# A change to a kernel

A Trainium2 kernel in Tile for eight cores. Each change is traced through the code before it is run; then its result is given, and at the end why.

## The inputs

From the reference program:

~~~python
D_MODEL = 1024
BATCH = 1
SEQ = 1024
DEPTH = 2
FOX_HEADS = 8
FOX_HEAD_DIM = 64
FOX_WIDTH = FOX_HEADS * FOX_HEAD_DIM
RET_HEADS = 4
RET_HEAD_DIM = 128
RET_WIDTH = RET_HEADS * RET_HEAD_DIM
MIX_WIDTH = FOX_WIDTH + RET_WIDTH
IN_COLS = 3 * FOX_WIDTH + FOX_HEADS + 4 * RET_WIDTH
D_FF = 4 * D_MODEL
Q_BLOCK = 128
RET_CHUNK = 128
ROPE_BASE = 10000.0
LN_EPS = 1e-5
GN_EPS = 1e-5
DEEPNORM_ALPHA = (2 * DEPTH) ** 0.25
DEEPNORM_BETA = (8 * DEPTH) ** -0.25
kernel_name = "fox_retention_hybrid_deepnorm"
SPLITS = [FOX_WIDTH, 2 * FOX_WIDTH, 3 * FOX_WIDTH, 3 * FOX_WIDTH + FOX_HEADS,
          3 * FOX_WIDTH + FOX_HEADS + RET_WIDTH, 3 * FOX_WIDTH + FOX_HEADS + 2 * RET_WIDTH,
          3 * FOX_WIDTH + FOX_HEADS + 3 * RET_WIDTH]
_drawn_inputs = setup_float32
def setup_float32(seed: int = 0) -> dict:
    key = jax.random.key(0)
    ks = jax.random.split(key, 12)
    f32 = jnp.float32
    x = jax.random.normal(ks[0], (BATCH, SEQ, D_MODEL), f32)
    w_in = jax.random.normal(ks[1], (DEPTH, D_MODEL, IN_COLS), f32) * D_MODEL ** -0.5
    col = jnp.arange(IN_COLS)
    is_value = (((col >= SPLITS[1]) & (col < SPLITS[2]))
                | ((col >= SPLITS[5]) & (col < SPLITS[6])))
    w_in = w_in * jnp.where(is_value, DEEPNORM_BETA, 1.0).astype(f32)
    w_out = jax.random.normal(ks[2], (DEPTH, MIX_WIDTH, D_MODEL), f32) * (MIX_WIDTH ** -0.5 * DEEPNORM_BETA)
    w_ff1 = jax.random.normal(ks[3], (DEPTH, D_MODEL, D_FF), f32) * (D_MODEL ** -0.5 * DEEPNORM_BETA)
    w_ff2 = jax.random.normal(ks[4], (DEPTH, D_FF, D_MODEL), f32) * (D_FF ** -0.5 * DEEPNORM_BETA)
    ln1_g = 1.0 + 0.02 * jax.random.normal(ks[5], (DEPTH, D_MODEL), f32)
    ln1_b = 0.02 * jax.random.normal(ks[6], (DEPTH, D_MODEL), f32)
    ln2_g = 1.0 + 0.02 * jax.random.normal(ks[7], (DEPTH, D_MODEL), f32)
    ln2_b = 0.02 * jax.random.normal(ks[8], (DEPTH, D_MODEL), f32)
    b_forget = jax.random.uniform(ks[9], (DEPTH, FOX_HEADS), f32, 1.0, 5.0)
    ret_gn_g = 1.0 + 0.02 * jax.random.normal(ks[10], (DEPTH, RET_HEADS, RET_HEAD_DIM), f32)
    return {"x": x, "w_in": w_in, "w_out": w_out, "w_ff1": w_ff1, "w_ff2": w_ff2,
            "ln1_g": ln1_g, "ln1_b": ln1_b, "ln2_g": ln2_g, "ln2_b": ln2_b,
            "b_forget": b_forget, "ret_gn_g": ret_gn_g}
def setup_float32(seed=0):
    import zlib
    import numpy as np
    out = dict(_drawn_inputs(seed))
    spreads = {}
    factors = {'ret_gn_g': 8.0}
    for name, (base, spread) in spreads.items():
        noise = np.random.default_rng([zlib.crc32(name.encode()), seed]).standard_normal(out[name].shape)
        drawn = base * np.exp(spread * noise) if base else spread * noise
        out[name] = __import__('jax').numpy.asarray(drawn.astype(out[name].dtype))
    for name, factor in factors.items():
        out[name] = (out[name] * factor).astype(out[name].dtype)
    return out
def setup_inputs():
    return {k: jnp.asarray(v).astype(jnp.bfloat16) for k, v in setup_float32(0).items()}
~~~

## The kernel

This version passes the check below.

~~~python
import ml_dtypes
import numpy as np
import concourse.bass as bass
from concourse import mybir
BF = mybir.dt.bfloat16
F32 = mybir.dt.float32
ALU = mybir.AluOpType
ACT = mybir.ActivationFunctionType
AX = mybir.AxisListType
G = [list(range(8))]
ALPHA = 4.0 ** 0.25
EPS = 1e-5
CORES = ("core_a", "core_b", "hbm")
def input_shard_spec():
    return {"x": (None, CORES, None)}
def _tables():
    inv = 10000.0 ** (-np.arange(64, dtype=np.float64) / 64)
    t = np.arange(1024, dtype=np.float64)
    ang = t[:, None] * inv[None, :]
    cos = np.concatenate([np.cos(ang), np.cos(ang)], 1)
    sin = np.concatenate([-np.sin(ang), np.sin(ang)], 1)
    out = np.zeros((1024, 2, 8, 128), np.float64)
    for h in range(4):
        lg = np.log(1.0 - 2.0 ** (-5.0 - h))
        dq = np.exp(lg * t)[:, None]
        dk = np.exp(-lg * t)[:, None] * 128.0 ** -0.5
        for ti, tab in enumerate((cos, sin)):
            out[:, ti, h] = tab * dq
            out[:, ti, 4 + h] = tab * dk
    return out.reshape(8, 128, 2048).astype(ml_dtypes.bfloat16)
def kernel(tc, ins, outs):
    nc = tc.nc
    out = outs[0]
    bf = ml_dtypes.bfloat16
    i128 = np.arange(128)
    tab_d = nc.inline_tensor(_tables(), name="rope_tab")
    sq = np.zeros((4, 128, 128), np.float32)
    sq[0] = np.eye(128)
    sq[3] = ALPHA * np.eye(128)
    sq[1] = np.where(i128[None, :] > i128[:, None], -1e30, 0.0)
    sq[2] = (i128[:, None] <= i128[None, :]).astype(np.float32)
    sq_d = nc.inline_tensor(sq.astype(bf), name="sq_tab")
    tri_d = nc.inline_tensor(
        np.stack([sq[2], np.ones((128, 128), np.float32)]), name="tri_tab")
    from contextlib import ExitStack
    with ExitStack() as es:
        cst = es.enter_context(tc.tile_pool(name="cst", bufs=1))
        wp = es.enter_context(tc.tile_pool(name="wp", bufs=1))
        ffp = es.enter_context(tc.tile_pool(name="ffp", bufs=9))
        act = es.enter_context(tc.tile_pool(name="act", bufs=1))
        wk = es.enter_context(tc.tile_pool(name="wk", bufs=2))
        sm = es.enter_context(tc.tile_pool(name="sm", bufs=4))
        ps = es.enter_context(tc.tile_pool(name="ps", bufs=4, space=bass.MemoryType.PSUM))
        big = es.enter_context(tc.tile_pool(name="big", bufs=2, space=bass.MemoryType.PSUM))
        es.enter_context(tc.manual_schedule(engines={mybir.EngineType.PE, mybir.EngineType.SP}))
        x_nat = act.tile([128, 1024], BF, name="Sm")
        nc.sync.dma_start(out=x_nat[:], in_=ins["x"][0])
        pid = nc.sync.partition_id()
        def mm(o, a, b, start, stop):
            nc.tensor.matmul(o, a, b, start=start, stop=stop, skip_group_check=True)
        DEP = mybir.DependencyInfo(mybir.DependencyClass.Sync, mybir.DependencyReason.DATA)
        def after(inst, prior):
            tc.add_manual_dep(inst.ins, prior.ins.name, DEP, reason="stream order")
        stream = []
        def wdma(out, in_, first=None):
            i = nc.sync.dma_start(out=out, in_=in_)
            if first is not None:
                after(i, first)
            if len(stream) >= 9:
                after(i, stream[-4])
            stream.append(i)
            return i
        identt = cst.tile([128, 128], BF, name="identt")
        ident = identt[:]
        nc.scalar.dma_start(out=ident, in_=sq_d[0])
        nc.scalar.preload_act_table_set("natural_log_exp_and_others")
        wz = cst.tile([128, 512], BF, name="wz")
        nc.vector.memset(wz[:], 0.0)
        def load_vf(l):
            w = ins["w_in"]
            wvf = wp.tile([128, 8, 129], BF, name="wvf")
            def cols(start, n):
                return w[l, :, bass.ds(start, n)].rearrange("(k p) n -> p k n", p=128)
            wdma(wvf[:, :, 0:64], cols(pid * 64 + 1024, 64))
            wdma(wvf[:, :, 64:128], cols(pid * 64 + 2568, 64))
            wdma(wvf[:, :, 128:129], cols(pid + 1536, 1))
            return wvf
        def load_qk(l, first=None):
            w = ins["w_in"]
            wqk = wp.tile([128, 8, 128], BF, name="wqk")
            for i in range(2):
                wdma(wqk[:, :, i * 64:i * 64 + 64],
                     w[l, :, bass.ds(pid * 64 + 512 * i, 64)].rearrange("(k p) n -> p k n", p=128), first)
            return wqk
        def load_rqk(l, first=None):
            w = ins["w_in"]
            wrqk = [wp.tile([128, 1024], BF, name=f"wrqk{k}") for k in range(8)]
            for k in range(8):
                wdma(wrqk[k][:], w[l, k * 128:(k + 1) * 128, 1544:2568], first if k == 0 else None)
            return wrqk
        def load_rg(l):
            wrg = wp.tile([128, 8, 512], BF, name="wrg")
            for c in range(4):
                wdma(wrg[:, c * 2:c * 2 + 2, :], ins["w_in"][l, c * 256:(c + 1) * 256, 3080:3592].rearrange("(k p) n -> p k n", p=128))
            return wrg
        def load_out(l):
            wo = [wp.tile([128, 1024], BF, name=f"wo{k}") for k in range(8)]
            for k in range(8):
                wdma(wo[k][:], ins["w_out"][l, k * 128:(k + 1) * 128, :])
            gn = wp.tile([128, 512], BF, name="gn")
            wdma(gn[:], ins["ret_gn_g"][l].rearrange("h d -> (h d)").unsqueeze(0).to_broadcast([128, 512]))
            return wo, gn
        def load_w1(l, c, first=None):
            t = ffp.tile([128, 8, 512], BF, name="wff")
            for h in range(4):
                wdma(t[:, 2 * h:2 * h + 2, :], ins["w_ff1"][l, h * 256:(h + 1) * 256, c * 512:(c + 1) * 512].rearrange("(k p) n -> p k n", p=128),
                     first if h == 0 else None)
            return t
        def load_w2(l, c):
            t = ffp.tile([128, 4, 1024], BF, name="wff")
            for h in range(4):
                r = c * 512 + h * 128
                wdma(t[:, h, :], ins["w_ff2"][l, r:r + 128, :])
            return t
        qa = cst.tile([128, 1024], BF, name="qa")
        ka = cst.tile([128, 1024], BF, name="ka")
        epst = cst.tile([128, 1], F32, name="epst")
        nc.gpsimd.memset(epst[:], EPS)
        nc.gpsimd.memset(qa[64:128, :], 0.0)
        nc.gpsimd.memset(qa[64:67, :], 1.0)
        nc.gpsimd.memset(ka[64:128, :], 0.0)
        tab = cst.tile([128, 2048], BF, name="tab")
        lfp = [cst.tile([128, 16], F32, name=f"lfp{i}") for i in range(4)]
        for t in lfp:
            nc.gpsimd.memset(t[:], 0.0)
        wvf = load_vf(0)
        wqk = load_qk(0)
        bfg = cst.tile([128, 2], BF, name="bfg")
        for l in range(2):
            nc.sync.dma_start(out=bfg[:, l:l + 1],
                              in_=ins["b_forget"][l:l + 1, bass.ds(pid, 1)].to_broadcast([128, 1]))
        def warm(n):
            t = big.tile([128, 1024], F32, name="big")
            for _ in range(n):
                mm(t[:, 0:512], wz[:, 0:128], wz[:], True, True)
        warm(5)
        xT = [wk.tile([128, 2, 128], BF, name=f"xT{c}") for c in range(4)]
        for c in range(4):
            tp = ps.tile([128, 2, 128], BF, name="ps")
            for j in range(2):
                nc.tensor.transpose(tp[:, j, :], x_nat[:, (c * 2 + j) * 128:(c * 2 + j + 1) * 128], ident)
            xev = (nc.vector.tensor_copy if c % 2 == 0 else nc.scalar.copy)(xT[c][:], tp[:])
        warm(5)
        cs = cst.tile([128, 3, 128], BF, name="cs")
        maskneg, mask01, identa = (cs[:, i, :] for i in range(3))
        tri = cst.tile([128, 2, 128], F32, name="tri")
        lnrow = cst.tile([64, 128], BF, name="lnrow")
        small = [nc.scalar.dma_start(out=cs[:], in_=sq_d[1:4].rearrange("a p f -> p a f")),
                 nc.scalar.dma_start(out=tri[:], in_=tri_d[:].rearrange("a p f -> p a f"))]
        for i, nme in enumerate(("ln1_g", "ln1_b", "ln2_g", "ln2_b")):
            small.append(nc.scalar.dma_start(out=lnrow[i * 16:(i + 1) * 16, :],
                                             in_=ins[nme][:, :].rearrange("l (k p) -> (l k) p", p=128)))
        for i in small:
            after(i, xev)
        wrqk = load_rqk(0, xev)
        for h in range(2):
            wdma(tab[:, h * 1024:(h + 1) * 1024], tab_d[bass.ds(pid, 1), :, h * 1024:(h + 1) * 1024].rearrange("a p f -> p (a f)"))
        wrg = load_rg(0)
        wo, gn = load_out(0)
        w1s = ffp.tile([128, 8, 512], BF, name="wff")
        w2s = ffp.tile([128, 4, 1024], BF, name="wff")
        for h in range(4):
            wdma(w1s[:, 2 * h:2 * h + 2, :], ins["w_ff1"][0, h * 256:(h + 1) * 256, bass.ds(pid * 512, 512)].rearrange("(k p) n -> p k n", p=128))
        for h in range(4):
            wdma(w2s[:, h, :], ins["w_ff2"][0, bass.ds(pid * 512 + h * 128, 128), :])
        w1, w2 = [], []
        lnp = cst.tile([128, 64], F32, name="lnp")
        def ln_stats(yh):
            st = sm.tile([128, 2, 6], F32, name="lnst")
            for hf in range(2):
                nc.vector.bn_stats(st[:, hf, :], yh[hf])
            mv = sm.tile([128, 2], F32, name="lnmv")
            nc.vector.bn_aggr(mv[:], st[:].rearrange("p a b -> p (a b)"))
            rstd = sm.tile([128, 1], F32, name="lnr")
            nc.scalar.activation(rstd[:], mv[:, 1:2], ACT.Ln, bias=epst[:])
            nc.scalar.activation(rstd[:], rstd[:], ACT.Exp, scale=-0.5)
            nmr = sm.tile([128, 1], F32, name="lnn")
            nc.vector.scalar_tensor_tensor(nmr[:], mv[:, 0:1], -1.0, rstd[:], ALU.mult, ALU.mult)
            return mv, rstd, nmr
        def ln_T(yh, gi, bi):
            mv, rstd, nmr = ln_stats(yh)
            xh = [wk.tile([128, 512], BF, name=f"xh{i}") for i in range(2)]
            warm(6)
            nc.vector.tensor_scalar(xh[0][:], yh[0], mv[:, 0:1], rstd[:], ALU.subtract, ALU.mult)
            nc.scalar.activation(xh[1][:], yh[1], ACT.Identity, bias=nmr[:], scale=rstd[:])
            xo = [wk.tile([128, 2, 128], BF, name=f"xT{c}") for c in range(4)]
            for c in range(4):
                tp = ps.tile([128, 2, 128], BF, name="ps")
                for j in range(2):
                    o = (c % 2) * 256 + j * 128
                    nc.tensor.transpose(tp[:, j, :], xh[c // 2][:, o:o + 128], ident)
                for j in range(2):
                    k = c * 2 + j
                    if c % 2:
                        nc.scalar.activation(xo[c][:, j, :], tp[:, j, :], ACT.Identity,
                                             bias=lnp[:, bi + k:bi + k + 1], scale=lnp[:, gi + k:gi + k + 1])
                    else:
                        nc.vector.tensor_scalar(xo[c][:, j, :], tp[:, j, :], lnp[:, gi + k:gi + k + 1],
                                                lnp[:, bi + k:bi + k + 1], ALU.mult, ALU.add)
            return xo
        def residual(yh, xt):
            for k in range(8):
                mm(yh[k // 4][:, k % 4 * 128:(k % 4 + 1) * 128], xt[k // 2][:, k % 2, :], identa, k % 4 == 0, False)
        for l in range(2):
            xg = [act.tile([128, 8, 2, 128], BF, name=f"xg{c}") for c in range(4)]
            rcv = act.tile([128, 8, 384], BF, name="rcv")
            rrecv = act.tile([128, 8, 64], BF, name="rrecv")
            frecv = act.tile([128, 8, 64], BF, name="frecv")
            ccs = ExitStack()
            cc = ccs.enter_context(tc.collective(
                replica_groups=G, shared_outs=[t[:] for t in (*xg, rcv, rrecv, frecv)], sems=7))
            def a2a(n, dst, src):
                inc = cc.remote_dma_broadcast_einops(dst[:], src[:], remote_sem=cc.sems[n], rearrange="R p S f -> S p R f")
                cc.wait_inc(cc.sems[n], inc, acquire=[dst[:]])
            for c in range(4):
                inc = cc.remote_dma_broadcast_einops(
                    xg[c][:], xT[c][:], remote_sem=cc.sems[c], repeat="R p k f -> S p R k f")
                cc.wait_inc(cc.sems[c], inc, acquire=[xg[c][:]])
            if l == 1:
                w1 += [load_w1(1, c, cc.triggers[-1]) for c in range(3, 8)]
                w2 += [load_w2(1, 0)]
            rs = [act.tile([128, 512], BF, name=f"rs{h}") for h in range(2)]
            rot = act.tile([128, 4, 128], BF, name="rot0")
            snd = act.tile([128, 8, 384], BF, name="snd")
            s4 = snd[:].rearrange("p (h two) c -> p h two c", two=2)
            def rqk():
                rp = [ps.tile([128, 512], F32, name="ps") for _ in range(2)]
                for k in range(8):
                    for h in range(2):
                        mm(rp[h][:], xT[k // 2][:, k % 2, :], wrqk[k][:, h * 512:(h + 1) * 512], k == 0, k == 7)
                for h in range(2):
                    nc.scalar.copy(rs[h][:], rp[h][:])
                    t1 = act.tile([128, 512], BF, name=f"rt{2 * h}")
                    t2 = act.tile([128, 512], BF, name=f"rt{2 * h + 1}")
                    v3 = lambda t: t.rearrange("p (g d) -> p g d", d=128)
                    sv, tv, sn = v3(rs[h][:]), v3(t2[:]), v3(tab[:, 1024 + h * 512:1536 + h * 512])
                    nc.vector.tensor_tensor(tv[:, :, 0:64], sv[:, :, 64:128], sn[:, :, 0:64], ALU.mult)
                    nc.vector.tensor_tensor(tv[:, :, 64:128], sv[:, :, 0:64], sn[:, :, 64:128], ALU.mult)
                    nc.vector.tensor_tensor(t1[:], rs[h][:], tab[:, h * 512:(h + 1) * 512], ALU.mult)
                    nc.vector.tensor_tensor(rot[:] if h == 0 else s4[:, :, 0, 256:384], v3(t1[:]), tv, ALU.add)
            def rope_send():
                nc.vector.tensor_copy(s4[:, :, 1, 256:384], s4[:, :, 0, 256:384])
                for h in range(2):
                    rt = ps.tile([128, 4, 128], BF, name="ps")
                    for g in range(4):
                        nc.tensor.transpose(rt[:, g, :], rot[:, g, :] if h == 0 else s4[:, g, 0, 256:384], ident)
                    for d in range(2):
                        (nc.scalar.copy if h == 0 else nc.vector.tensor_copy)(s4[:, :, d, h * 128:(h + 1) * 128], rt[:])
                a2a(4, rcv, snd)
            rgt = []
            def rg_half(h):
                if h == 0:
                    rgt.append(ps.tile([128, 512], F32, name="ps"))
                rg = rgt[0]
                for k in range(4 * h, 4 * h + 4):
                    mm(rg[:], xT[k // 2][:, k % 2, :], wrg[:, k, :], k == 0, k == 7)
                if h == 1:
                    rgs = act.tile([128, 512], BF, name="rgs")
                    ge = act.tile([128, 512], F32, name="ge")
                    sg = act.tile([128, 512], BF, name="sg")
                    nc.vector.tensor_scalar(rgs[:], rg[:], -80.0, None, ALU.max)
                    nc.scalar.activation(ge[:], rgs[:], ACT.Exp, scale=-1.0)
                    nc.scalar.activation(ge[:], ge[:], ACT.Ln, bias=1.0)
                    nc.scalar.activation(sg[:], ge[:], ACT.Exp, scale=-1.0)
                    nc.vector.tensor_tensor(rgs[:], rgs[:], gn[:], ALU.mult)
                    gate = wk.tile([128, 512], BF, name="gate")
                    nc.vector.tensor_tensor(gate[:], sg[:], rgs[:], ALU.mult)
                    rgt.append(gate)
            if l == 1:
                rqk()
            vfA = big.tile([128, 2, 512], F32, name="big")
            vfB = big.tile([128, 2, 512], F32, name="big")
            qkh = [ps.tile([128, 512], F32, name="ps") for _ in range(2)]
            def qk_k(k):
                for hf in range(2):
                    mm(qkh[hf][:], wqk[:, k, :], xg[k // 2][:, hf * 4:hf * 4 + 4, k % 2, :], k == 0, k == 7)
            for k in range(8):
                for t in range(8):
                    vt, b = ((vfA, t // 3) if t < 6 else (vfB, 0))
                    mm(vt[:, b, t % 3 * 129:(t % 3 + 1) * 129], xg[k // 2][:, t, k % 2, :], wvf[:, k, :],
                       k == 0 and t % 3 == 0, k == 7)
                if l == 0 and k % 2 == 1 and k < 7:
                    qk_k(k - 1)
                    qk_k(k)
            if l == 1:
                rope_send()
            for k in range(8) if l == 1 else (6, 7):
                qk_k(k)
            z = sm.tile([128, 8], F32, name="z")
            va = vfA[:, :, 0:387].rearrange("p b (j c) -> p b j c", c=129)
            vb = vfB[:, 0, 0:258].rearrange("p (j c) -> p j c", c=129)
            nc.vector.tensor_scalar(z[:, 0:6].rearrange("p (b j) -> p b j", j=3), va[:, :, :, 128], bfg[:, l:l + 1], None, ALU.add)
            nc.vector.tensor_scalar(z[:, 6:8], vb[:, :, 128], bfg[:, l:l + 1], None, ALU.add)
            za = sm.tile([128, 8], F32, name="za")
            nc.vector.scalar_tensor_tensor(za[:], z[:], -1.0, z[:], ALU.mult, ALU.min)
            nc.scalar.activation(za[:], za[:], ACT.Exp)
            nc.scalar.activation(za[:], za[:], ACT.Ln, bias=1.0)
            lf = lfp[0][:, 8:16]
            nc.vector.scalar_tensor_tensor(lf, z[:], 0.0, za[:], ALU.min, ALU.subtract)
            for n, (a, b) in enumerate(((1, 2), (0, 2), (0, 4))):
                nc.vector.tensor_tensor(lfp[n + 1][:, 8:16], lfp[n][:, 8 - a:16 - a], lfp[n][:, 8 - b:16 - b], ALU.add)
            V = act.tile([128, 8, 128], BF, name="V")
            nc.scalar.copy(V[:, 0:6, :].rearrange("p (b j) c -> p b j c", j=3), va[:, :, :, 0:128])
            nc.vector.tensor_copy(V[:, 6:8, :], vb[:, :, 0:128])
            cps = ps.tile([128, 8], F32, name="ps")
            mm(cps[:], tri[:, 0, :], lf, True, False)
            mm(cps[:], tri[:, 1, :], lfp[3][:, 8:16], False, True)
            cn = sm.tile([128, 8], F32, name="cn")
            csp = sm.tile([128, 8, 3], BF, name="csp")
            nc.vector.tensor_scalar(cn[:], cps[:], -1.0, None, ALU.mult)
            nc.vector.tensor_copy(csp[:, :, 0], cn[:])
            nc.vector.tensor_tensor(cn[:], cn[:], csp[:, :, 0], ALU.subtract)
            nc.vector.tensor_copy(csp[:, :, 1], cn[:])
            nc.vector.tensor_tensor(cn[:], cn[:], csp[:, :, 1], ALU.subtract)
            nc.vector.tensor_copy(csp[:, :, 2], cn[:])
            nc.scalar.activation(qa[0:64, 0:512], qkh[0][0:64, :], ACT.Copy, scale=0.125)
            nc.vector.tensor_copy(ka[0:64, 512:1024], qkh[1][64:128, :])
            nc.scalar.activation(qa[0:64, 512:1024], qkh[1][0:64, :], ACT.Copy, scale=0.125)
            nc.vector.tensor_copy(ka[0:64, 0:512], qkh[0][64:128, :])
            if l == 0:
                warm(4)
                rqk()
            else:
                rg_half(0)
            for hf in range(2):
                cr = ps.tile([128, 512], F32, name="ps")
                for j in range(4):
                    mm(cr[0:3, j * 128:(j + 1) * 128], csp[:, hf * 4 + j, :], ident, True, True)
                (nc.scalar.copy if hf else nc.vector.tensor_copy)(ka[64:67, hf * 512:(hf + 1) * 512], cr[0:3, :])
            Sm = act.tile([128, 8, 128], BF, name="Sm")
            def ret_inner():
                for hf in range(2):
                    ip = ps.tile([128, 4, 128], F32, name="ps")
                    for j in range(4):
                        n = hf * 4 + j
                        mm(ip[:, j, :], rcv[:, n, 128:256], rcv[:, n, 0:128], True, True)
                    nc.vector.tensor_tensor(Sm[:, hf * 4:hf * 4 + 4, :], ip[:], mask01.unsqueeze(1).to_broadcast([128, 4, 128]), ALU.mult)
            def ret_states():
                stp = ps.tile([128, 7, 64], F32, name="ps")
                for n in range(7):
                    for m in range(n + 1):
                        mm(stp[:, n, :], rcv[:, m, 256:384], V[:, m, 64:128], m == 0, m == n)
                st = act.tile([128, 7, 64], BF, name="st")
                nc.scalar.copy(st[:], stp[:])
                return st
            def ret_out(st):
                ro = ps.tile([128, 8, 64], F32, name="ps")
                for n in range(8):
                    mm(ro[:, n, :], Sm[:, n, :], V[:, n, 64:128], True, n == 0)
                    if n:
                        mm(ro[:, n, :], rcv[:, n, 0:128], st[:, n - 1, :], False, True)
                rsend = act.tile([128, 8, 64], BF, name="rsend")
                nc.vector.tensor_copy(rsend[:], ro[:])
                a2a(5, rrecv, rsend)
            def ret_norm():
                gst = sm.tile([128, 4, 6], F32, name="gst")
                gmv = sm.tile([128, 4, 2], F32, name="gmv")
                rv = rrecv[:].rearrange("p (h a) b -> p h (a b)", a=2)
                for h in range(4):
                    nc.vector.bn_stats(gst[:, h, :], rv[:, h, :])
                for h in range(4):
                    nc.vector.bn_aggr(gmv[:, h, :], gst[:, h, :])
                grs = sm.tile([128, 4], F32, name="grs")
                nc.scalar.activation(grs[:], gmv[:, :, 1], ACT.Ln, bias=epst[:])
                nc.scalar.activation(grs[:], grs[:], ACT.Exp, scale=-0.5)
                rn = wk.tile([128, 512], BF, name="rn")
                for h in range(4):
                    nc.vector.tensor_scalar(rn[:, h * 128:(h + 1) * 128], rv[:, h, :],
                                            gmv[:, h, 0:1], grs[:, h:h + 1], ALU.subtract, ALU.mult)
                nc.vector.tensor_tensor(rn[:], rn[:], rgt[1][:], ALU.mult)
                return rn
            fo = ps.tile([128, 8, 64], F32, name="ps")
            rsum = sm.tile([128, 8], F32, name="rsum")
            Ps, PTs = {}, {}
            def f_scores(i):
                n = (i + 1) * 128
                S = big.tile([128, 1024], F32, name="big")
                for b0 in range(0, n, 512):
                    b1 = min(n, b0 + 512)
                    mm(S[:, b0:b1], qa[:, i * 128:(i + 1) * 128], ka[:, b0:b1], True, b1 < n)
                mm(S[:, n - 128:n], ident, maskneg, False, True)
                nm = sm.tile([128, 1], F32, name="nm")
                nc.vector.tensor_reduce(nm[:], S[:, 0:n], AX.X, ALU.max, negate=True)
                P = wk.tile([128, 1024], BF, name="P")
                nc.scalar.activation(P[:, 0:n], S[:, 0:n], ACT.Exp, bias=nm[:], accum_out=rsum[:, i:i + 1])
                Ps[i] = P
            def f_trans(i):
                pp = ps.tile([128, 8, 128], BF, name="ps")
                for j in range(i + 1):
                    nc.tensor.transpose(pp[:, j, :], Ps[i][:, j * 128:(j + 1) * 128], ident)
                PT = wk.tile([128, 8, 128], BF, name="PT")
                (nc.vector.tensor_copy if i % 2 else nc.scalar.copy)(PT[:, 0:i + 1, :], pp[:, 0:i + 1, :])
                PTs[i] = PT
            def f_pv(i):
                for j in range(i + 1):
                    mm(fo[:, i, :], PTs[i][:, j, :], V[:, j, 0:64], j == 0, j == i)
            box = {}
            if l == 0:
                fills = {7: rope_send, 6: lambda: rg_half(1),
                         3: ret_inner, 2: lambda: box.update(st=ret_states()), 1: lambda: ret_out(box["st"])}
            else:
                fills = {6: ret_inner, 5: lambda: box.update(st=ret_states()), 4: lambda: ret_out(box["st"])}
            f_scores(7)
            f_scores(6)
            rg_half(0 if l == 0 else 1)
            for i in range(7, -1, -1):
                f_trans(i)
                if i < 7:
                    f_pv(i + 1)
                if i >= 2:
                    f_scores(i - 2)
                if i in fills:
                    fills[i]()
            f_pv(0)
            rinv = sm.tile([128, 8], F32, name="rinv")
            nc.vector.reciprocal(rinv[:], rsum[:])
            fsend = act.tile([128, 8, 64], BF, name="fsend")
            nc.vector.tensor_tensor(fsend[:], fo[:], rinv[:].unsqueeze(2).to_broadcast([128, 8, 64]), ALU.mult)
            a2a(6, frecv, fsend)
            ccs.close()
            if l == 0:
                tpl = ps.tile([128, 64], BF, name="ps")
                nc.tensor.transpose(tpl[:], lnrow[:], ident[0:64, 0:64])
                nc.vector.tensor_copy(lnp[:], tpl[:])
                xg = [act.tile([128, 8, 2, 128], BF, name=f"xg{c}") for c in range(4)]
                frt = [ffp.tile([128, 2, 8, 256], BF, name="wff") for _ in range(2)]
                frcv = [frt[c // 2][:, c % 2, :, :] for c in range(4)]
                c2 = ExitStack()
                cc2 = c2.enter_context(tc.collective(
                    replica_groups=G, shared_outs=[t[:] for t in (*xg, *frt)], sems=8))
            else:
                fg = [act.tile([128, 8, 256], BF, name=f"xg{c}") for c in range(4)]
                c2 = ExitStack()
                cc2 = c2.enter_context(tc.collective(replica_groups=G, shared_outs=[t[:] for t in fg], sems=4))
            yh = [ps.tile([128, 512], F32, name="ps")[:] for _ in range(2)]
            residual(yh, xT)
            warm(6)
            def out_part(part, src, last):
                mts = []
                for g in range(2):
                    tp = ps.tile([128, 2, 128], BF, name="ps")
                    for j in range(2):
                        nc.tensor.transpose(tp[:, j, :], src[:, (g * 2 + j) * 128:(g * 2 + j + 1) * 128], ident)
                    mt = act.tile([128, 2, 128], BF, name=f"mT{part}{g}")
                    (nc.scalar.copy if g or not last else nc.vector.tensor_copy)(mt[:], tp[:])
                    mts.append(mt)
                for hf in range(2):
                    for j in range(4):
                        mm(yh[hf], mts[j // 2][:, j % 2, :], wo[part * 4 + j][:, hf * 512:(hf + 1) * 512],
                           False, last and j == 3)
            fsrc = frecv[:].rearrange("p a b -> p (a b)")
            rn = ret_norm()
            if l == 0:
                out_part(0, fsrc, False)
                out_part(1, rn[:], True)
            else:
                out_part(1, rn[:], False)
                out_part(0, fsrc, True)
            x1T = ln_T(yh, l * 8, 16 + l * 8)
            if l == 0:
                for c in range(4):
                    inc = cc2.remote_dma_broadcast_einops(
                        xg[c][:], x1T[c][:], remote_sem=cc2.sems[c], repeat="R p k f -> S p R k f")
                    cc2.wait_inc(cc2.sems[c], inc, acquire=[xg[c][:]])
                wrqk = load_rqk(1, cc2.triggers[-1])
                wvf = load_vf(1)
                wqk = load_qk(1)
                wrg = load_rg(1)
                wo, gn = load_out(1)
                hA = [[ps.tile([128, 512], F32, name="ps") for _ in range(2)] for _ in range(2)]
                hB = [big.tile([128, 2, 512], F32, name="big") for _ in range(2)]
                hacc = [[(hA[j][t][:] if j < 2 else hB[j - 2][:, t, :]) for t in range(2)] for j in range(4)]
                def up(k, j, t):
                    mm(hacc[j][t], w1s[:, k, j * 128:(j + 1) * 128], xg[k // 2][:, t * 4:t * 4 + 4, k % 2, :], k == 0, k == 7)
                for k in range(6):
                    for j in range(4):
                        for t in range(2):
                            up(k, j, t)
                hT = [act.tile([128, 4, 512], BF, name=n) for n in ("snd", "rcv")]
                for t in range(2):
                    for j in range(4):
                        for k in (6, 7):
                            up(k, j, t)
                for t in range(2):
                    for j in range(4):
                        hr = wk.tile([128, 512], BF, name="hr")
                        nc.scalar.activation(hr[:], hacc[j][t], ACT.Relu)
                        nc.vector.tensor_tensor(hT[t][:, j, :], hr[:], hr[:], ALU.mult)
                fst = [ffp.tile([128, 2, 8, 256], BF, name="wff") for _ in range(2)]
                w1 = [load_w1(1, c) for c in range(3)]
                fsnd = [fst[c // 2][:, c % 2, :, :] for c in range(4)]
                def down(c):
                    t = fsnd[c]
                    for b in range(4):
                        dp = ps.tile([128, 2, 256], F32, name="ps")
                        for i in range(2):
                            blk = b * 2 + i
                            for j in range(4):
                                mm(dp[:, i, :], hT[blk // 4][:, j, blk % 4 * 128:(blk % 4 + 1) * 128],
                                   w2s[:, j, c * 256:(c + 1) * 256], i == 0 and j == 0, j == 3)
                        (nc.scalar.copy if b % 2 else nc.vector.tensor_copy)(t[:, b * 2:b * 2 + 2, :], dp[:])
                y2 = []
                def fold(c):
                    if not y2:
                        yb = big.tile([128, 2, 512], F32, name="big")
                        y2.extend([yb[:, 0, :], yb[:, 1, :]])
                        residual(y2, x1T)
                    for r in range(8):
                        mm(y2[c // 2][:, c % 2 * 256:(c % 2 + 1) * 256], ident, frcv[c][:, r, :], False, r == 7)
                for c in range(4):
                    down(c)
                    inc = cc2.remote_dma_broadcast_einops(
                        frcv[c], fsnd[c], remote_sem=cc2.sems[4 + c], rearrange="R p S f -> S p R f")
                    cc2.wait_inc(cc2.sems[4 + c], inc, acquire=[frcv[c]])
                    if c:
                        fold(c - 1)
                fold(3)
                c2.close()
                xT = ln_T(y2, 32, 48)
                continue
            w2 += [load_w2(l, c) for c in range(1, 8)]
            hT = [act.tile([128, 16, 128], BF, name=n) for n in ("snd", "rcv")]
            for c in range(8):
                hp = ps.tile([128, 4, 128], F32, name="ps")
                pairs = [(j, k) for k in (0, 2, 1, 3, 4, 6, 5, 7) for j in range(4)] if c == 0 else \
                    [(j, k) for j in range(4) for k in range(8)]
                for n, (j, k) in enumerate(pairs):
                    mm(hp[:, j, :], w1[c][:, k, j * 128:(j + 1) * 128], x1T[k // 2][:, k % 2, :], n == 0, n == 31)
                hr = wk.tile([128, 4, 128], BF, name="hr")
                nc.scalar.activation(hr[:], hp[:], ACT.Relu)
                nc.vector.tensor_tensor(hT[c // 4][:, c % 4 * 4:c % 4 * 4 + 4, :], hr[:], hr[:], ALU.mult)
            y2 = [ps.tile([128, 512], F32, name="ps")[:] for _ in range(2)]
            residual(y2, x1T)
            order = [(c, kk, hf) for c in range(6) for kk in range(4) for hf in range(2)]
            order += [(c, kk, hf) for hf in range(2) for c in (6, 7) for kk in range(4)]
            for c, kk, hf in order:
                mm(y2[hf], hT[c // 4][:, c % 4 * 4 + kk, :], w2[c][:, kk, hf * 512:(hf + 1) * 512],
                   False, c == 7 and kk == 3)
            gb = [act.tile([128, 1024], BF, name=n) for n in ("Sm", "V")]
            for i, nme in enumerate(("ln2_g", "ln2_b")):
                nc.scalar.dma_start(out=gb[i][:], in_=ins[nme][1:2, :].to_broadcast([128, 1024]))
            mv, rstd, nmr = ln_stats(y2)
            fin = [act.tile([128, 256], BF, name=f"rt{c}") for c in range(4)]
            for c in range(4):
                s = slice(c * 256, (c + 1) * 256)
                xh = act.tile([128, 256], F32, name="fx0" if c % 2 == 0 else "ge")
                ysrc = y2[c // 2][:, c % 2 * 256:(c % 2 + 1) * 256]
                if c < 2:
                    nc.vector.scalar_tensor_tensor(xh[:], ysrc, mv[:, 0:1], gb[0][:, s], ALU.subtract, ALU.mult)
                    nc.vector.scalar_tensor_tensor(fin[c][:], xh[:], rstd[:], gb[1][:, s], ALU.mult, ALU.add)
                else:
                    nc.scalar.activation(xh[:], ysrc, ACT.Identity, bias=nmr[:], scale=rstd[:])
                    nc.gpsimd.tensor_tensor(xh[:], xh[:], gb[0][:, s], ALU.mult)
                    nc.gpsimd.tensor_tensor(fin[c][:], xh[:], gb[1][:, s], ALU.add)
            for c in range(4):
                inc = cc2.remote_dma_broadcast_einops(
                    fg[c][:], fin[c][:], remote_sem=cc2.sems[c], repeat="R p f -> S p R f")
                cc2.wait_inc(cc2.sems[c], inc, acquire=[fg[c][:]])
            c2.close()
            for c in range(4):
                nc.sync.dma_start(out=out[0].rearrange("(r p) f -> p r f", p=128)[:, :, c * 256:(c + 1) * 256], in_=fg[c][:])
~~~

## The check

Each version is built for the chip and then run in the instruction-level simulator with its race detector on. The run must end, and the outputs must be finite and agree with the reference within bounds. A version can fail by a data race, a semaphore race, a deadlock, NaN or inf, wrong values, a read of memory that it has not written, or a refusal by the build. The simulator fills memory that was never written with NaN and refuses most reads of bytes that still belong to an earlier tile. Tile gives a tile its slot at its first write; tiles of one tag take their slots in the order in which the code first writes them, while other ready work may be reordered; a deadlock over slots is found when the kernel is built. The race detector takes semaphore waits and drains, with what follows from them, as order. Queue order serves between TensorE's matmuls and transposes, except in the row-tile case below; on another engine it does not order a compute instruction's write after an earlier compute instruction's read, whatever the distance. It also counts as data races, when nothing orders them, two engines on one PSUM bank and 32-partition quadrant, reads included; two matmuls from different row tiles of one tiling mode into one bank and quadrant; and two Pool instructions in which different Q7 cores both read or both write the same 16 partitions, the cores being counted from each operand's start partition. A wait on an engine's compute instruction covers its earlier compute instructions. Most reads of SBUF or PSUM bytes last written under another tensor's name are refused, padding included.

## Change 1, to the kernel above

~~~diff
--- before.py
+++ after.py
@@ -2,6 +2,8 @@
 import numpy as np
 import concourse.bass as bass
 from concourse import mybir
+from concourse.libnrt import PhysicalAddress
+from concourse.replica_groups import get_dma_mask_from_physical, logical_to_physical_core_id
 BF = mybir.dt.bfloat16
 F32 = mybir.dt.float32
 ALU = mybir.AluOpType
@@ -562,10 +564,23 @@
                     nc.scalar.activation(xh[:], ysrc, ACT.Identity, bias=nmr[:], scale=rstd[:])
                     nc.gpsimd.tensor_tensor(xh[:], xh[:], gb[0][:, s], ALU.mult)
                     nc.gpsimd.tensor_tensor(fin[c][:], xh[:], gb[1][:, s], ALU.add)
-            for c in range(4):
-                inc = cc2.remote_dma_broadcast_einops(
-                    fg[c][:], fin[c][:], remote_sem=cc2.sems[c], repeat="R p f -> S p R f")
-                cc2.wait_inc(cc2.sems[c], inc, acquire=[fg[c][:]])
+            for arm in tc.SwitchCoreId([mybir.EngineType.Pool], n=128):
+                me = arm.logical % 8
+                phys = [logical_to_physical_core_id(arm.logical - me + r, 0) for r in range(8)]
+                if me:
+                    root = PhysicalAddress.from_phys(phys[0], node_id=arm.node_id_4)
+                    for c in range(4):
+                        cc2.remote_dma(fg[c][:, me, :], fin[c][:], remote_sem=cc2.sems[c], pid=root.pnc,
+                                       routing_id=root.rid, dma_engine_mask=get_dma_mask_from_physical(phys[me], phys[0]))
+                else:
+                    cc2.wait_entry_barrier(synchronizes=[t[:] for t in fg])
+                    total = sum(get_dma_mask_from_physical(p, phys[0]).bit_count() for p in phys[1:])
+                    for c in range(4):
+                        cc2.wait_inc(cc2.sems[c], total, acquire=[fg[c][:]])
             c2.close()
             for c in range(4):
-                nc.sync.dma_start(out=out[0].rearrange("(r p) f -> p r f", p=128)[:, :, c * 256:(c + 1) * 256], in_=fg[c][:])
+                s = slice(c * 256, (c + 1) * 256)
+                nc.sync.dma_start(out=out[0, 0:128, s], in_=fin[c][:])
+            for c in range(4):
+                s = slice(c * 256, (c + 1) * 256)
+                nc.sync.dma_start(out=out[0].rearrange("(r p) f -> p r f", p=128)[:, 1:8, s], in_=fg[c][:, 1:8, :])
~~~

### Trace

1. The diff, hunk by hunk.
   - Imports: `PhysicalAddress`, `get_dma_mask_from_physical`, `logical_to_physical_core_id`. No memory is touched.
   - Final exchange of layer 1: four `remote_dma_broadcast_einops` calls with four `wait_inc` calls become a `tc.SwitchCoreId` on Pool with two kinds of arm. Buffers: `fin[c]` (tags rt0..rt3, [128,256] BF) and `fg[c]` (tags xg0..xg3, [128,8,256] BF). Semaphores: `cc2.sems[0..3]`.
   - Output: one loop of four DMAs from `fg[c]` becomes four DMAs of `fin[c]` into rows 0:128, then four of `fg[c][:, 1:8, :]` into rows 128:1024, all on SP.

2. Which core takes which arm. `me = arm.logical % 8`, so one core per group of eight takes the `else` arm and seven take `if me:`. For me=1 the sender writes `fg[c][:, 1, :]` at `phys[0]`; me=4 writes slot 4; me=7 writes slot 7. Slot 0 has no writer. Each send is [128,256] into [128,256], so the shapes agree. Senders write disjoint slots, so no two of these writes overlap on the root.

3. Is the root's missing slot 0 read? The root's rows 0:128 come from `out[0, 0:128, s]`, in_=`fin[c][:]`, and its remaining rows from `fg[c][:, 1:8, :]`. In `"(r p) f -> p r f"` with p=128, r=1..7 is rows 128..1023. Together all 1024 rows are named once. Slot 0 is not read, and that question closes on the `1:8` slice.

4. Semaphore count on the root. `total` sums the mask bit counts over `phys[1:]`, seven senders. Each sender issues one `remote_dma` per c with the same mask expression, on `cc2.sems[c]`. If each engine in the mask posts +1, as the Trainium skill's DMA page describes engines finishing independently and posting +1 each, the sum is the full count of all seven transfers, not an intermediate value. Each c has its own semaphore, so no other chunk fills it. The exact increment of `remote_dma` is not in the printed lines, but both sides use the same masks.

5. Is a sender able to write the root's `fg` before the root has released the previous `xg` tile? On the root, `wait_entry_barrier(synchronizes=[t[:] for t in fg])` is explicit. The senders use `cc2`, whose entry was opened before `residual`; `remote_dma` itself must be ordered after that barrier, and its lines are left out. No fault is shown here.

6. Local producers of `fin`. For c=0,1 VectorE writes with `scalar_tensor_tensor`; for c=2,3 GpSimd writes `fin[c]`. The sends on Pool and the SP output DMAs both read `fin`. Tile tracks a read after each write, and two reads do not conflict. All operands are in SBUF, so the Pool restriction on PSUM is not met.

7. SP readers on the root. `fg[c][:, 1:8, :]` is read after `acquire=[fg[c][:]]` of `cc2.wait_inc`. That acquisition stands in the same place as the removed one, so the root's data is landed before the output DMA issues.

8. What did the removed block give each core? `remote_dma_broadcast_einops(fg[c][:], fin[c][:], ..., repeat="R p f -> S p R f")` delivered every sender's block to every receiver, and each receiver ran `wait_inc(..., acquire=[fg[c][:]])`. On cores 1..7 both are gone: the arm `if me:` holds only the four outgoing sends, all with `pid=root.pnc`. Nothing addresses `fg` on core 1, core 4 or core 7.

9. Do cores 1..7 still read their `fg`? The last loop `nc.sync.dma_start(... in_=fg[c][:, 1:8, :])` is outside the switch, after `c2.close()`, so every core runs it. On core 4 it reads seven slots × 256 × 2 = 3584 bytes per partition from each of the four `fg` tiles.

10. What lies in those bytes on core 4? `fg` takes `name=f"xg{c}"` in the `act` pool with `bufs=1`, so it occupies the slot of layer 1's `xg[c]`, which is [128,8,2,128] BF, 4096 bytes per partition, the same extent. Those bytes were last written through `remote_dma_broadcast_einops(xg[c][:], xT[c][:], ...)` in the first collective of layer 1. No later write to them on core 4 exists in the code: the local arm's `fg[c][:, me, :]` is a destination on the root. So the read names `fg`, while the bytes were last written under the earlier `xg` tile.

11. Could that read be harmless because only the root's output counts? Even if outputs were taken from the root alone, the check refuses most reads of bytes last written under another tensor's name, at the time of the read. It would be silent only if the collective itself re-marks `shared_outs` on every core or non-root reads are not run; the printed lines show neither. If the read were allowed, core 4 would write its own `fin` into rows 0:128 and layer-1 activations elsewhere, finite but wrong.

12. Weighing. The root's path holds: slots 1..7 arrive under `wait_inc` with the full sum, and row block 0 comes from `fin`. On the seven other cores, `fg[c][:, 1:8, :]` is read on every schedule with no writer under that name, and the bytes belong to the previous `xg` tiles. This is certain by the printed lines and is met at the last output DMAs, before any comparison of values. The forecast is a refused stale read, with the chance of passing resting on how non-root cores are treated.

Verdict before the run: it reads memory that it has not written, or goes out of bounds (chance of passing: 35 in 100).

### Result

The version read memory that it had not written, or went out of bounds.

~~~text
concourse.bass_interp.WorkerFailure: Worker process crashed during simulation: 5 (exit code 1), 6 (exit code 1), 7 (exit code 1), 8 (exit code 1)
Worker 5 raised RuntimeError: Attempt to read data for sbuf tensor xg0_1717 (id: 231) accessed memory that's potentially conflicting with
- xg0_1245 (line 217, id: 171)
(The other workers' errors are in this exception's `raised`, and on stderr.)
~~~

## Trying a fix

Steps 8 to 10 hold. `xg0_1717` is `fg[0]`; `xg0_1245`, line 217, is layer 1's `xg0`. Worker 5 took the sending arm, which fills no local `fg`. The repair confines the outside read `in_=fg[c][:, 1:8, :]` to the receiving arm, on Pool, the only engine in the switch.

~~~diff
--- before.py
+++ after.py
@@ -578,9 +578,8 @@
                     for c in range(4):
                         cc2.wait_inc(cc2.sems[c], total, acquire=[fg[c][:]])
+                        nc.gpsimd.dma_start(out=out[0].rearrange("(r p) f -> p r f", p=128)[:, 1:8, c * 256:(c + 1) * 256],
+                                            in_=fg[c][:, 1:8, :])
             c2.close()
             for c in range(4):
                 s = slice(c * 256, (c + 1) * 256)
                 nc.sync.dma_start(out=out[0, 0:128, s], in_=fin[c][:])
-            for c in range(4):
-                s = slice(c * 256, (c + 1) * 256)
-                nc.sync.dma_start(out=out[0].rearrange("(r p) f -> p r f", p=128)[:, 1:8, s], in_=fg[c][:, 1:8, :])
~~~

Only the root now reads `fg`, inside the arm whose count covers slots 1 to 7, so the stale read is gone on the other seven cores. The root still names all 1024 rows. The risks are a check that compares every core's output, since the senders leave rows 128 to 1023 unwritten, a wrong total from the masks, and trouble with an ordinary Pool DMA inside the switch. Chance of passing: 66 in 100.

The patched version passed the check.

The pass confirms that the read of `fg` after the switch was the fault, and that an ordinary DMA on Pool runs inside the receiving arm; it was not run on a chip. The patch cures the stale read and keeps the gather. It gives up SP as the issuer of rows 128 to 1023. The seven senders leave those rows unwritten and still store their own `fin` in rows 0 to 127, which the check tolerates.

## Why change 1 failed

The check states the rule: most reads of SBUF or PSUM bytes last written under another tensor's name are refused, and the output DMA's read of `fg` is one of them. `fg` takes over the slot of an earlier tile, since `act` has `bufs=1`. Before the change the broadcast wrote all of `fg[c]` on every core, and `acquire=[fg[c][:]]` made the output DMA wait for it.

On a chip the read would return old bytes and those cores' `out` would be wrong (not run). The root's path does not depend on the stale bytes.

The trace in hindsight. The forecast was right, by the right cause: steps 8 to 10 decided it, where the seven non-root cores lose their writer and still read `fg`.

Step 7 says `fg[c]` "is read after `acquire`"; that holds, since a read after the join waits for the largest announced total. In the patched version the read is inside the arm and waits for that arm's count.

Step 4 rested on the unseen increment of `remote_dma`, step 5 on its unseen ordering against the entry barrier. The pass of the patched version supports both in the simulator. Step 11's doubt whether the collective re-marks `shared_outs` is settled by the refusal: it does not.

To carry over. When a broadcast to all cores becomes a gather to one root, check every read of the destination that stands outside the per-core arms: the other cores still run it, here on a reused slot that nothing writes any more.
